# A change to a kernel

A Trainium2 kernel in Tile for eight cores. Each change is traced through the code before it is run; then its result is given, and at the end why.

## The inputs

From the reference program:

~~~python
D_MODEL = 1024
BATCH = 1
SEQ = 2048
DEPTH = 1
CHUNK = 64
RWKV_HEADS = 16
RWKV_HEAD_DIM = 64
RWKV_WIDTH = RWKV_HEADS * RWKV_HEAD_DIM
DECAY_LORA = 64
ICLR_LORA = 64
S5_GROUPS = 32
S5_GROUP_DIM = 16
S5_WIDTH = S5_GROUPS * S5_GROUP_DIM
S5_STATE = 64
SHIFT_WIDTH = 3 * RWKV_WIDTH + DECAY_LORA + ICLR_LORA
IN_WIDTH = SHIFT_WIDTH + RWKV_WIDTH + 2 * S5_WIDTH + 2 * D_MODEL
SPLIT_POINTS = (SHIFT_WIDTH,
                SHIFT_WIDTH + RWKV_WIDTH,
                SHIFT_WIDTH + RWKV_WIDTH + S5_WIDTH,
                SHIFT_WIDTH + RWKV_WIDTH + 2 * S5_WIDTH,
                SHIFT_WIDTH + RWKV_WIDTH + 2 * S5_WIDTH + D_MODEL)
RWKV_SPLITS = (RWKV_WIDTH, 2 * RWKV_WIDTH, 3 * RWKV_WIDTH, 3 * RWKV_WIDTH + DECAY_LORA)
RMS_EPS = 1e-6
LNX_EPS = 64e-5
DT_MIN = 1e-3
DT_MAX = 1e-1
kernel_name = 'rwkv7_s5_gated_hybrid_block'
_first_inputs = setup_float32
_narrow_inputs = setup_float32
~~~

The reference program's inputs, by name, type and shape, before any split over the cores:

~~~text
x: bfloat16 [1, 2048, 1024]
norm_g: bfloat16 [1, 1024]
w_in: bfloat16 [1, 1024, 7296]
mu_shift: bfloat16 [1, 3200]
w0: bfloat16 [1, 1024]
w_up: bfloat16 [1, 64, 1024]
a0: bfloat16 [1, 1024]
a_up: bfloat16 [1, 64, 1024]
k_k: bfloat16 [1, 1024]
k_a: bfloat16 [1, 1024]
r_k: bfloat16 [1, 16, 64]
lnx_g: bfloat16 [1, 1024]
lnx_b: bfloat16 [1, 1024]
lam_re: bfloat16 [1, 32, 64]
lam_im: bfloat16 [1, 32, 64]
log_dt: bfloat16 [1, 32]
b_re: bfloat16 [1, 32, 64, 16]
b_im: bfloat16 [1, 32, 64, 16]
c_re: bfloat16 [1, 32, 16, 64]
c_im: bfloat16 [1, 32, 16, 64]
d_skip: bfloat16 [1, 32, 16]
w_glu: bfloat16 [1, 512, 1024]
b_glu: bfloat16 [1, 1024]
p_a: bfloat16 [1, 1024, 1024]
p_b: bfloat16 [1, 512, 1024]
w_out: bfloat16 [1, 1024, 1024]
final_g: bfloat16 [1024]
~~~

## The kernel

This version passes the check below. Parts that the changes do not touch are left out, as marked.

~~~python
import math
import numpy as np
import ml_dtypes
from concourse import mybir
import concourse.bass as bass
BF = mybir.dt.bfloat16
F32 = mybir.dt.float32
I32 = mybir.dt.int32
A = mybir.AluOpType
AF = mybir.ActivationFunctionType
W8 = ("core_a", "core_b", "hbm")
GROUP = [list(range(8))]
CDEC = math.exp(-0.5)
def input_shard_spec():
    return {
        "w0": (None, W8), "a0": (None, W8), "k_k": (None, W8), "k_a": (None, W8),
        "r_k": (None, W8, None), "lnx_g": (None, W8), "lnx_b": (None, W8),
        "w_up": (None, None, W8), "a_up": (None, None, W8),
        "lam_re": (None, W8, None), "lam_im": (None, W8, None), "log_dt": (None, W8),
        "b_re": (None, W8, None, None), "b_im": (None, W8, None, None),
        "c_re": (None, W8, None, None), "c_im": (None, W8, None, None),
        "d_skip": (None, W8, None),
    }
def _consts():
# ... lines 25 to 27 left out
    def add(name, a):
        nonlocal pos
        a = np.asarray(a, np.float32)
        cols[name] = (pos, pos + a.shape[1])
        parts.append(a)
        pos += a.shape[1]
# ... lines 34 to 36 left out
    def two(m):
        return np.concatenate([m, m], 0)
# ... lines 39 to 55 left out
    add("J9", np.tile(np.arange(9.0), (128, 1)))
    return cols, np.concatenate(parts, 1).astype(ml_dtypes.bfloat16)
def kernel(tc, ins, outs):
    nc = tc.nc
    out = outs[0]
    V, S, G, T, SY = nc.vector, nc.scalar, nc.gpsimd, nc.tensor, nc.sync
    from contextlib import ExitStack
    st = ExitStack()
    with st:
        cp = st.enter_context(tc.sbuf_pool(name="cp", bufs=1))
        wk = st.enter_context(tc.sbuf_pool(name="wk", bufs=2))
        ps = st.enter_context(tc.psum_pool(name="ps", bufs=1))
        pid = nc.partition_id()
        def mm_ps(name, shape=(128, 512), dt=F32):
            return ps.tile(list(shape), dt, name=name, tag="mm", bufs=2)
        def ym_ps(name, shape=(128, 512), dt=F32):
            return ps.tile(list(shape), dt, name=name, tag="ym", bufs=1)
        def wk_ps(name, shape=(128, 8, 64), dt=F32):
            return ps.tile(list(shape), dt, name=name, tag="wkp", bufs=1)
        def tl_ps(name, shape=(128, 512), dt=F32):
            return ps.tile(list(shape), dt, name=name, tag="ym", bufs=1)
        nhalf = cp.tile([128, 16], F32, name="nhalf")
        G.memset(nhalf[:], -0.5)
        ones64 = cp.tile([128, 64], F32, name="ones64")
        G.memset(ones64[:], 1.0)
        cols, cdata = _consts()
        cdram = nc.inline_tensor(cdata, name="kconst")
        ct = cp.tile([128, cdata.shape[1]], BF, name="ct")
        x = ins["x"]
        w_in = ins["w_in"][0]
        xo = wk.tile([128, 2, 1024], BF, name="xo", tag="gt", bufs=1)
        gcol = cp.tile([128, 8], BF, name="gcol")
        for hf in range(2):
            for bb in range(2):
                (SY if bb == 0 else S).dma_start(out=xo[64 * bb:64 * bb + 64, hf, :], in_=x[0, bass.ds(pid * 64 + 1024 * hf + 512 * bb, 64), :])
            if hf == 0:
                S.dma_start(out=ct[:], in_=cdram[:, :])
                SY.dma_start(out=gcol[:], in_=ins["norm_g"][0].rearrange("(k p) -> p k", p=128))
        def C(n):
            a, b_ = cols[n]
            return ct[:, a:b_]
        names = ["mu_r", "mu_k", "mu_v", "mu_x", "w0", "a0", "k_k", "k_a", "r_k", "lnx_g", "lnx_b"]
        NP = len(names)
        pbf = cp.tile([128, NP], BF, name="pbf")
        mu = ins["mu_shift"][0]
        wp = {}
        def load_w(n, src):
            wp[n] = cp.tile([128, 8, 128], BF, name=f"w_{n}")
            SY.dma_start(out=wp[n][:], in_=src.rearrange("(k p) c -> p k c", p=128))
        def load_p(n):
            src = ins[n][0]
            if n == "r_k":
                src = src.rearrange("h n -> (h n)")
            i = names.index(n)
            SY.dma_start(out=pbf[:, i:i + 1], in_=src.unsqueeze(1))
        def load_pw(n, base):
            load_w(n, w_in[:, bass.ds(pid * 128 + base, 128)])
        wup = cp.tile([128, 128], BF, name="wup")
        aup = cp.tile([128, 128], BF, name="aup")
# ... lines 115 to 117 left out
        SY.dma_start(out=pbf[:, 0:3], in_=mu[0:3072].rearrange("(i c) -> c i", i=3)[bass.ds(pid * 128, 128), :])
        SY.dma_start(out=pbf[:, 3:4], in_=mu[3072:3200].unsqueeze(1))
        load_pw("k", 1024)
        SY.dma_start(out=wup[0:64, :], in_=ins["w_up"][0])
        SY.dma_start(out=aup[64:128, :], in_=ins["a_up"][0])
# ... lines 123 to 129 left out
        wp["u"] = cp.tile([128, 8, 128], BF, name="w_u")
        SY.dma_start(out=wp["u"][:, :, 0:64], in_=w_in[:, bass.ds(pid * 64 + 4224, 64)].rearrange("(k p) c -> p k c", p=128))
        G.tensor_copy(wp["u"][:, :, 64:128], wp["u"][:, :, 0:64])
        pf = cp.tile([128, NP], F32, name="pf")
# ... lines 134 to 136 left out
        def P(n):
            i = names.index(n)
            return pf[:, i:i + 1]
        bonesR = cp.tile([128, 128], BF, name="bonesR")
        V.tensor_scalar(bonesR[:], C("bones"), P("r_k"), 1.0, op0=A.mult, op1=A.mult)
        pd = cp.tile([128, 8], F32, name="pd")
        V.tensor_scalar(pd[:, 0:4], pf[:, 0:4], -1.0, 1.0, op0=A.mult, op1=A.add)
        V.tensor_scalar(pd[:, 4:6], pf[:, 4:6], 0.5, 0.0, op0=A.mult, op1=A.add)
        V.tensor_scalar(pd[:, 6:7], P("k_a"), 0.5, 0.0, op0=A.mult, op1=A.add)
        V.tensor_scalar(pd[:, 7:8], P("k_a"), -0.5, 1.0, op0=A.mult, op1=A.add)
        def s5_setup():
            sp = st.enter_context(tc.sbuf_pool(name="s5", bufs=1))
            sc = sp
            scr = wk.tile([128, 2056], F32, name="scr", tag="gt", bufs=1)
            used = [1028]
            def tl(n, shape, dt=F32):
                if n in ("tab", "rho", "xl"):
                    return sp.tile(shape, dt, name=n)
                sz = int(np.prod(shape[1:]))
                w = sz if dt != BF else (sz + 1) // 2
                o = used[0]
                used[0] += w
                assert used[0] <= 2056, (n, used[0])
                v = scr[0:shape[0], o:o + w]
                if dt != F32:
                    v = v.bitcast(dt)[:, 0:sz]
                dims = shape[1:]
                if len(dims) == 2:
                    v = v.rearrange("p (a b) -> p a b", a=dims[0])
                elif len(dims) == 3:
                    v = v.rearrange("p (a b c) -> p a b c", a=dims[0], b=dims[1])
                return v
            lr = tl("lr", [128, 4], BF)
            li = tl("li", [128, 4], BF)
# ... lines 171 to 173 left out
            for h in range(2):
                sl = slice(64 * h, 64 * h + 64)
                SY.dma_start(out=lr[sl], in_=ins["lam_re"][0].rearrange("g p -> p g"))
                SY.dma_start(out=li[sl], in_=ins["lam_im"][0].rearrange("g p -> p g"))
                a, b_ = ("b_re", "b_im") if h == 0 else ("b_im", "b_re")
                SY.dma_start(out=br[sl, 0], in_=ins[a][0].rearrange("g p h -> p g h"))
                SY.dma_start(out=br[sl, 1], in_=ins[b_][0].rearrange("g p h -> p g h"))
                a, b_ = ("c_re", "c_im") if h == 0 else ("c_im", "c_re")
                SY.dma_start(out=cr[:, 0, sl], in_=ins[a][0].rearrange("g h p -> (g h) p"))
                SY.dma_start(out=cr[:, 1, sl], in_=ins[b_][0].rearrange("g h p -> (g h) p"))
            SY.dma_start(out=ld[:], in_=ins["log_dt"][0].partition_broadcast(128))
            dsk = tl("dsk", [128, 4], BF)
# ... lines 186 to 195 left out
            J = C("J9").unsqueeze(1).to_broadcast([128, 4, 9])
# ... lines 197 to 203 left out
            def sincos(ph, ki, r):
                V.tensor_scalar(ki, ph, 1 / (2 * math.pi), 0.0, op0=A.mult, op1=A.add)
                V.scalar_tensor_tensor(out=r, in0=ki, scalar=-2 * math.pi, in1=ph, op0=A.mult, op1=A.add)
                V.tensor_scalar(r, r, -3.1415925, 3.1415925, op0=A.max, op1=A.min)
# ... lines 208 to 213 left out
            io = wk.tile([128, 257], I32, name="io", tag="s5x", bufs=1)
            G.iota(io[:], pattern=[[1, 257]], base=0, channel_multiplier=0)
            iof = wk.tile([128, 257], F32, name="iof", tag="ma", bufs=1)
# ... lines 217 to 250 left out
            Y = tl("Y", [128, 2, 4, 16])
# ... lines 252 to 268 left out
            X = scr[:, 128:256].rearrange("p (a b c) -> p a b c", a=2, b=4)
# ... lines 270 to 273 left out
            def cmul(o, a, pa, b_, pb, n, shape, sgn):
                ta = wk.tile(shape, F32, name=n + "a", tag="s5f", bufs=2)
                tb = wk.tile(shape, F32, name=n + "b", tag="s5f", bufs=2)
                G.tensor_tensor(ta[:], a, pa, op=A.mult)
                V.tensor_tensor(tb[:], b_, pb, op=A.mult)
                V.tensor_tensor(o, ta[:], tb[:], op=(A.add if sgn > 0 else A.subtract))
# ... lines 280 to 282 left out
            CA = sc.tile([128, 4, 16, 16], BF, name="CA")
# ... lines 284 to 286 left out
            M2 = sc.tile([128, 4, 8, 16], BF, name="M2")
            cmul(M2[:], X[:, 1].unsqueeze(2).to_broadcast(sh8), pw[:, 1, :, 1:9].unsqueeze(3).to_broadcast(sh8),
                 X[:, 0].unsqueeze(2).to_broadcast(sh8), pw[:, 0, :, 1:9].unsqueeze(3).to_broadcast(sh8), "m2", sh8, -1)
            Wa = wk.tile([128, 2, 4, 8, 16], BF, name="Wa", tag="e2", bufs=3)
# ... lines 291 to 297 left out
            Wr = wk.tile([128, 2, 4, 8, 16], BF, name="Wr", tag="e2", bufs=3)
            for l in range(8):
                G.tensor_copy(Wr[:, :, :, l, :], Wa[:, :, :, 7 - l, :])
            W = sc.tile([128, 2, 4, 128], BF, name="Wl")
# ... lines 302 to 306 left out
            Bp = wk.tile([128, 4, 15, 16], BF, name="Bp", tag="m2", bufs=2)
# ... lines 308 to 313 left out
            D = sc.tile([128, 4, 128], BF, name="Dm")
# ... lines 315 to 322 left out
            rho = sc.tile([128, 4], F32, name="rho")
            V.tensor_copy(rho[:], mag[:, :, 8])
            xl = sc.tile([128, 4, 1], F32, name="xl")
            return dict(xl=xl, CA=CA, M2=M2, W=W, D=D, rho=rho, tab=tab)
        s5 = {}
        def s5_half(hf, uT):
            if not s5:
                s5.update(s5_setup())
            us = nc.dram_tensor(f"us{hf}", [8, 16, 4, 128], BF)
            for g in range(4):
                SY.dma_start(out=us[:, :, g, :].rearrange("l h c -> h l c"), in_=uT[16 * g:16 * g + 16])
            uU = wk.tile([128, 4, 128], BF, name="uU", tag="uU", bufs=1)
# ... lines 335 to 340 left out
            ra = wk.tile([128, 4, 128], F32, name="ra", tag="s5f", bufs=2)
# ... lines 342 to 345 left out
            rb = wk.tile([128, 4, 128], F32, name="rb", tag="s5f", bufs=2)
            V.tensor_tensor(rb[:], w2[:], tab[:, 0, :, c0 + 1:c0 + 129], op=A.mult)
            V.tensor_tensor(ra[:], ra[:], rb[:], op=A.add)
            xs_ = wk.tile([128, 4, 129], F32, name="xs", tag="s5x", bufs=1)
# ... lines 350 to 353 left out
            for g in range(4):
                V.tensor_tensor_scan(out=xs_[:, g, 1:129], data0=s5["rho"][:, g:g + 1].to_broadcast([128, 128]),
                                     data1=ra[:, g], initial=xs_[:, g, 0:1], op0=A.mult, op1=A.add)
            s5["xs"] = s5["xl"]
            G.tensor_copy(s5["xl"][:], xs_[:, :, 128:129])
            xc = wk.tile([128, 2, 4, 128], BF, name="xc", tag="m2", bufs=2)
            G.tensor_tensor(xc[:, 0], xs_[:, :, 0:128], tab[:, 1, :, c0:c0 + 128], op=A.mult)
            G.tensor_tensor(xc[:, 1], xs_[:, :, 0:128], tab[:, 0, :, c0:c0 + 128], op=A.mult)
            yp = tl_ps("yp", (128, 4, 128))
            for g in range(4):
                T.matmul(yp[:, g], lhsT=s5["CA"][:, g, 8:16].rearrange("p l h -> p (l h)"), rhs=xc[:, 0, g], start=True, stop=False)
                T.matmul(yp[:, g], lhsT=s5["M2"][:, g].rearrange("p l h -> p (l h)"), rhs=xc[:, 1, g], start=False, stop=False)
                T.matmul(yp[:, g], lhsT=s5["D"][:, g], rhs=uU[:, g], start=False, stop=True)
            xh = wk.tile([128, 512], F32, name="xh", tag="s5f", bufs=2)
            ypf = yp[:].rearrange("p g c -> p (g c)")
            S.activation(xh[:], ypf, AF.Copy, scale=0.5)
            s_ = wk.tile([128, 512], F32, name="s_", tag="s5f", bufs=2)
            S.activation(s_[:], xh[:], AF.Square)
            V.tensor_scalar(s_[:], s_[:], 4 * 0.044715, 1.0, op0=A.mult, op1=A.add)
            V.tensor_tensor(s_[:], s_[:], xh[:], op=A.mult)
            S.activation(s_[:], s_[:], AF.Tanh, scale=2 * math.sqrt(2 / math.pi))
            yg = wk.tile([128, 4, 128], BF, name="yg", tag="uU", bufs=1)
            V.scalar_tensor_tensor(out=yg[:].rearrange("p g c -> p (g c)"), in0=s_[:], scalar=1.0, in1=xh[:], op0=A.add, op1=A.mult)
            ys = nc.dram_tensor(f"ys{hf}", [8, 16, 4, 128], BF)
            SY.dma_start(out=ys[:].rearrange("l h g c -> (l h) g c"), in_=yg[:])
            yT = wk.tile([128, 8, 128], BF, name="yT", tag="e2", bufs=3)
            for d in range(2):
                for g in range(4):
                    o = 64 * d + 16 * g
                    SY.dma_start(out=yT[o:o + 16], in_=ys[:, :, g, :].rearrange("l h c -> h l c"))
            yr = wk.tile([128, 8, 2, 64], BF, name="yr", tag="e2", bufs=3)
            for bb in range(2):
                G.tensor_copy(yr[:, :, bb, :].rearrange("p s (c l) -> p l s c", l=8),
                              yT[:, :, 64 * bb:64 * bb + 64].rearrange("p l (s c) -> p l s c", s=8))
            return yr
        def rsq_bcast(sq, scale, addv, floor, n, mm_ps=mm_ps):
            cpv = mm_ps(n + "c", (128, 8))
            for tt in range(4):
                T.matmul(cpv[:, 2 * tt:2 * tt + 2], lhsT=sq[:, 128 * tt:128 * tt + 128], rhs=C("hsel"), start=True, stop=True)
            rn = wk.tile([128, 8], F32, name=n + "rn", tag=n + "rn", bufs=2)
            if floor is not None:
                V.tensor_scalar(rn[:], cpv[:], floor, 0.0, op0=A.max, op1=A.add)
            else:
                V.tensor_scalar(rn[:], cpv[:], scale, addv, op0=A.mult, op1=A.add)
            G.tensor_tensor(rn[:], rn[:], nhalf[:, 0:8], op=A.pow)
            rb_ = wk.tile([128, 8, 64], BF, name=n + "rb", tag=n + "rsb", bufs=1)
            G.tensor_copy(rb_[:], rn[:].unsqueeze(2).to_broadcast([128, 8, 64]))
            bp = mm_ps(n + "b")
            rbf = rb_[:].rearrange("p a b -> p (a b)")
            for tt in range(4):
                T.matmul(bp[:, 128 * tt:128 * tt + 128], lhsT=rbf[:, 128 * tt:128 * tt + 128], rhs=C("ident"), start=True, stop=True)
            return bp
        TAGS = {"sk": ("t1", 3), "kr": ("t1", 3), "sq": ("t1", 3), "ysq": ("y", 3), "tg": ("t1", 3), "bb": ("t1", 3), "ic": ("ic", 1),
                "kh": ("kh", 1), "kk": ("kk", 1), "X0": ("X0", 2), "X": ("X", 4), "T": ("T", 2), "Z1": ("Z", 3),
# ... lines 408 to 410 left out
        def bt(n, shape=(128, 512), dt=BF, bufs=2):
            tag, bufs = TAGS.get(n, (n, 2))
            return wk.tile(list(shape), dt, name=n, tag=tag, bufs=bufs)
        HS = (slice(0, 64), slice(64, 128))
        state = dict(q={})
        hTs = []
        hs = cp.tile([128, 4, 8, 64], BF, name="hs")
        def own_hT():
            for hf in range(2):
                ss = wk.tile([128, 1], F32, name="ss", tag="ss", bufs=2)
                rs = wk.tile([128, 1], F32, name="rs", tag="rs", bufs=2)
                jk = wk.tile([128, 1024], BF, name="jk", tag="e2", bufs=3)
# ... lines 423 to 425 left out
                xs = wk.tile([128, 1024], BF, name="xsn", tag="e2", bufs=3)
# ... lines 427 to 433 left out
        def gather_h(b):
            hg = wk.tile([128, 8, 512], BF, name="hg", tag="hg", bufs=2)
            with tc.collective(replica_groups=GROUP, shared_outs=[hg[:]], sems=1) as cc:
                (recv,) = cc.sems
                inc = cc.remote_dma_broadcast_einops(hg[:], hs[:, b].rearrange("p k f -> p (k f)"), remote_sem=recv, repeat="R p f -> S p R f")
                cc.wait_inc(recv, inc, acquire=[hg[:]])
            hv = hg[:].rearrange("p r (k f) -> p k r f", k=8)
            return [hv[:, k] for k in range(8)]
        def proj(hT, n, N=512):
            p_ = mm_ps("p" + n, (128, N))
            for k in range(8):
                T.matmul(p_[:], lhsT=wp[n][:, k, :], rhs=hT[k], start=(k == 0), stop=(k == 7))
            return p_
        def block(b, hT, uT, ya):
            z = {}
            for i, n in enumerate(("x", "k", "r", "v")):
                mi = {"r": 0, "k": 1, "v": 2, "x": 3}[n]
                p_ = proj(hT, n)
                q = wk.tile([128, 513], BF, name="q" + n, tag="q", bufs=2)
                if b == 0:
                    G.memset(q[:, 0:1], 0.0)
                else:
                    G.tensor_copy(q[:, 0:1], state["q"][n][:])
                S.activation(q[:, 1:513], p_[:], AF.Copy, scale=pf[:, mi:mi + 1])
                cy = wk.tile([128, 1], BF, name="cy" + n, tag="cy" + n, bufs=2)
# ... lines 459 to 462 left out
            S.activation(z["x"][0:64], z["x"][0:64], AF.Tanh)
            pw_ = mm_ps("pw")
            T.matmul(pw_[:], lhsT=wup[:], rhs=z["x"][:], start=True, stop=True)
            thw = bt("thw", dt=F32)
            S.activation(thw[:], pw_[:], AF.Tanh, bias=pd[:, 4:5], scale=0.5)
            pa_ = mm_ps("pa")
            T.matmul(pa_[:], lhsT=aup[:], rhs=z["x"][:], start=True, stop=True)
            tha = bt("tha", dt=F32)
            S.activation(tha[:], pa_[:], AF.Tanh, bias=pd[:, 5:6], scale=0.5)
            cum = thw[:].rearrange("p (c t) -> p c t", c=8)
            for c in range(8):
                V.tensor_tensor_scan(out=cum[:, c, :], data0=ones64[:], data1=thw[:, 64 * c:64 * c + 64], initial=0.0, op0=A.add, op1=A.add)
            Pt = bt("Pt", (128, 8, 66))
            G.memset(Pt[:, :, 1:2], 1.0)
# ... lines 477 to 479 left out
            PC = bt("PC", (128, 8), F32)
            S.activation(PC[:], cum[:, :, 63], AF.Exp, scale=-CDEC / 2)
            dP = bt("dP", (128, 8, 64))
            G.tensor_tensor(dP[:], C("I2").unsqueeze(1).to_broadcast([128, 8, 64]), PC[:].unsqueeze(2).to_broadcast([128, 8, 64]), op=A.mult)
            gp = proj(hT, "ga")
            tg = bt("tg")
            S.activation(tg[:], gp[:], AF.Tanh, scale=0.5)
            gg = bt("gg")
            V.scalar_tensor_tensor(out=gg[:], in0=tg[:], scalar=1.0, in1=gp[:], op0=A.add, op1=A.mult)
            up = proj(hT, "u")
            o = uT[:, :, 64 * (b % 2):64 * (b % 2) + 64].rearrange("p l c -> p c l")
            S.activation(o, up[:].rearrange("p (c l) -> p c l", l=8), AF.Copy)
            ic = bt("ic")
            G.tensor_scalar(ic[:], tha[:], 0.5, 0.5, op0=A.mult, op1=A.add)
            sk = bt("sk")
            S.activation(sk[:], tha[:], AF.Identity, scale=pd[:, 6:7], bias=pd[:, 7:8])
# ... lines 496 to 505 left out
            AR = bt("AR", (128, 8, 128))
# ... lines 507 to 517 left out
            for n, src, rhs in (("Vc", v8(z["v"]), lambda h, c: C("C2")[HS[h], :]),
                                ("Kh", Kt[:], lambda h, c: dP[HS[h], c, :]),
                                ("Bh", Bt[:], lambda h, c: dP[HS[h], c, :]),
                                ("At", AR[:, :, 0:64], lambda h, c: C("nI2")[HS[h], :])):
                p_ = wk_ps(n + "p")
                for c in range(8):
                    for h in range(2):
                        T.matmul(p_[HS[h], c, :], lhsT=src[HS[h], c, :], rhs=rhs(h, c), start=True, stop=True)
                tm[n] = bt("t" + n, (128, 8, 64))
                S.activation(tm[n][:], p_[:], AF.Copy)
            NB = bt("NB", (128, 8, 128))
            KB = bt("KB", (128, 8, 128))
            for dst, src in ((NB, Bt), (KB, Kt)):
                for q4 in range(2):
                    p_ = wk_ps("sc", (128, 4, 128))
                    for c in range(4):
                        for h in range(2):
                            T.matmul(p_[HS[h], c, :], lhsT=src[HS[h], 4 * q4 + c, :], rhs=AR[HS[h], 4 * q4 + c, :], start=True, stop=True)
                    V.tensor_tensor(dst[:, 4 * q4:4 * q4 + 4, :], p_[:], C("smask").unsqueeze(1).to_broadcast([128, 4, 128]), op=A.mult)
            XP = ps.tile([128, 8, 64], F32, name="XP", tag="XP", bufs=1)
            TP = ps.tile([128, 8, 64], F32, name="TP", tag="TP", bufs=1)
            Xm = bt("X", (128, 8, 64))
            Tm = bt("T", (128, 8, 64))
            CQ = (range(0, 4), range(4, 8))
            CS = (slice(0, 4), slice(4, 8))
# ... lines 543 to 547 left out
            for q in range(2):
                X0 = bt("X0", (128, 4, 64))
                V.tensor_tensor(X0[:], NB[:, CS[q], 0:64], C("m1").unsqueeze(1).to_broadcast(sh4), op=A.mult)
                V.tensor_tensor(Xm[:, CS[q], :], X0[:], C("I2").unsqueeze(1).to_broadcast(sh4), op=A.add)
                for c in CQ[q]:
# ... lines 553 to 557 left out
            for m in (2, 4, 8, 16, 32):
                zp = ps.tile([128, 8, 64], F32, name="zz", tag="zz", bufs=1)
                Xn = bt("X", (128, 8, 64))
                Tn = bt("T", (128, 8, 64)) if m != 32 else None
                for q in range(2):
                    for c in CQ[q]:
                        for h in range(2):
                            T.matmul(zp[HS[h], c, :], lhsT=NB[HS[h], c, 0:64], rhs=Tm[HS[h], c, :], start=True, stop=True)
                    Z1 = bt("Z1", (128, 4, 64))
                    V.tensor_tensor(Z1[:], zp[:, CS[q], :], C(f"z{m}").unsqueeze(1).to_broadcast(sh4), op=A.mult)
# ... lines 568 to 571 left out
                        S.activation(Tn[:, CS[q], :], TP[:, CS[q], :], AF.Copy)
                    for c in CQ[q]:
                        for h in range(2):
                            T.matmul(XP[HS[h], c, :], lhsT=Z1[HS[h], c % 4, :], rhs=Xm[HS[h], c, :], start=False, stop=True, skip_group_check=True)
                    S.activation(Xn[:, CS[q], :], XP[:, CS[q], :], AF.Copy)
                Xm, Tm = Xn, Tn
            p_ = wk_ps("wt")
            for c in range(8):
                for h in range(2):
                    T.matmul(p_[HS[h], c, :], lhsT=tm["At"][HS[h], c, :], rhs=Xm[HS[h], c, :], start=True, stop=True)
            WT = bt("WT", (128, 8, 64))
            S.activation(WT[:], p_[:], AF.Copy)
            p_ = wk_ps("lv")
            for c in range(8):
                for h in range(2):
                    T.matmul(p_[HS[h], c, :], lhsT=KB[HS[h], c, 0:64], rhs=tm["Vc"][HS[h], c, :], start=True, stop=True)
            LV = bt("LV", (128, 8, 64))
            S.activation(LV[:], p_[:], AF.Copy)
            return locals()
        def back(L):
            b, Xm, LV, WT, tm, PC, AR, KB, NB, rk, z, gg, ya = (L[n] for n in "b Xm LV WT tm PC AR KB NB rk z gg ya".split())
            if b == 0:
                Sb = wk.tile([128, 64], BF, name="Sb", tag="Sb", bufs=17)
                Sf = wk.tile([128, 64], F32, name="Sf", tag="Sf", bufs=3)
                G.memset(Sb[:], 0.0)
                G.memset(Sf[:], 0.0)
                state["S"] = (Sb, Sf)
            Ss, Us = [], []
            chp = ps.tile([128, 8, 64], F32, name="chp", tag="ch", bufs=1)
            for c in range(8):
                Sb, Sf = state["S"]
                Ss.append(Sb)
                pu = chp[:, 2 * c % 8, :]
                for h in range(2):
                    T.matmul(pu[HS[h], :], lhsT=Xm[HS[h], c, :], rhs=LV[HS[h], c, :], start=True, stop=False)
                for h in range(2):
                    T.matmul(pu[HS[h], :], lhsT=WT[HS[h], c, :], rhs=Sb[HS[h], :], start=False, stop=True)
                U = wk.tile([128, 64], BF, name="U", tag="U", bufs=9)
                S.activation(U[:], pu, AF.Copy)
                Us.append(U)
                pss = chp[:, (2 * c + 1) % 8, :]
                for h in range(2):
                    T.matmul(pss[HS[h], :], lhsT=tm["Kh"][HS[h], c, :], rhs=tm["Vc"][HS[h], c, :], start=True, stop=False)
                for h in range(2):
                    T.matmul(pss[HS[h], :], lhsT=tm["Bh"][HS[h], c, :], rhs=U[HS[h], :], start=False, stop=True)
                Sb2 = wk.tile([128, 64], BF, name="Sb", tag="Sb", bufs=17)
                Sf2 = wk.tile([128, 64], F32, name="Sf", tag="Sf", bufs=3)
                V.scalar_tensor_tensor(out=Sb2[:], in0=Sf[:], scalar=PC[:, c:c + 1], in1=pss, op0=A.mult, op1=A.add)
                V.scalar_tensor_tensor(out=Sf2[:], in0=Sf[:], scalar=PC[:, c:c + 1], in1=pss, op0=A.mult, op1=A.add)
                state["S"] = (Sb2, Sf2)
            yp = ym_ps("yy", (128, 8, 64))
            for c in range(8):
                for h in range(2):
                    o = yp[HS[h], c, :]
                    T.matmul(o, lhsT=Ss[c][HS[h], :], rhs=AR[HS[h], c, 64:128], start=True, stop=False)
                    T.matmul(o, lhsT=tm["Vc"][HS[h], c, :], rhs=KB[HS[h], c, 64:128], start=False, stop=False)
                    T.matmul(o, lhsT=Us[c][HS[h], :], rhs=NB[HS[h], c, 64:128], start=False, stop=True)
            y0 = bt("y0")
            S.activation(y0[:], yp[:].rearrange("p c t -> p (c t)"), AF.Copy)
            ysq = bt("ysq")
            V.tensor_tensor(ysq[:], y0[:], y0[:], op=A.mult)
            rb2 = rsq_bcast(ysq, 1.0 / 64, 64e-5, None, "ln", ym_ps)
            y1 = bt("y1")
            V.tensor_tensor(y1[:], y0[:], rb2[:], op=A.mult)
            bp = ym_ps("bon")
            T.matmul(bp[:], lhsT=bonesR[:], rhs=rk[:], start=True, stop=True)
            bv = bt("bv")
            V.tensor_tensor(bv[:], z["v"][:], bp[:], op=A.mult)
            y2 = bt("y2")
            yav = ya[:, :, b % 2, :]
            v3 = lambda t_: t_[:].rearrange("p (s f) -> p s f", s=8)
            if b == 3:
                V.scalar_tensor_tensor(out=y2[:], in0=y1[:], scalar=P("lnx_g"), in1=bv[:], op0=A.mult, op1=A.add)
                V.scalar_tensor_tensor(out=yav, in0=v3(y2), scalar=P("lnx_b"), in1=v3(gg), op0=A.add, op1=A.mult)
            else:
                S.activation(y2[:], y1[:], AF.Identity, scale=P("lnx_g"), bias=P("lnx_b"))
                G.tensor_tensor(y2[:], y2[:], bv[:], op=A.add)
                G.tensor_tensor(yav, v3(y2), v3(gg), op=A.mult)
        tw = {}
        def own_gates():
            sgd = nc.dram_tensor("sgd", [128, 20, 256], BF)
            m0 = 0
            for tag, nm in (("bigC", 4), ("bigA", 8), ("bigB", 8)):
                wm = cp.tile([128, 8, 128 * nm], BF, name="wm" + tag, tag=tag)
                SY.dma_start(out=wm[:], in_=w_in[:, 4736 + 128 * m0:4736 + 128 * (m0 + nm)].rearrange("(k p) c -> p k c", p=128))
                for mm in range(nm):
                    m = m0 + mm
                    if m % 2 == 0:
                        p_ = tl_ps("pm", (128, 2, 256))
                    for k in range(8):
                        T.matmul(p_[:, m % 2, :], lhsT=wm[:, k, 128 * mm:128 * mm + 128], rhs=hs[:, :, k, :], start=(k == 0), stop=(k == 7))
                    if m % 2 == 1:
                        sg = wk.tile([128, 2, 256], BF, name="sg", tag="sgs", bufs=2)
                        S.activation(sg[:], p_[:], AF.Tanh, scale=0.5)
                        if m < 4:
                            V.scalar_tensor_tensor(out=sg[:], in0=sg[:], scalar=1.0, in1=p_[:], op0=A.add, op1=A.mult)
                        SY.dma_start(out=sgd[:, m - 1:m + 1, :], in_=sg[:])
                m0 += nm
            return sgd
        def tail_weights():
            pa_w = cp.tile([128, 8, 1024], BF, name="pa_w", tag="bigA")
            SY.dma_start(out=pa_w[:], in_=ins["p_a"][0].rearrange("(k p) c -> p k c", p=128))
            wo_w = cp.tile([128, 8, 1024], BF, name="wo_w", tag="bigB")
            SY.dma_start(out=wo_w[:], in_=ins["w_out"][0].rearrange("(k p) c -> p k c", p=128))
            wg = cp.tile([128, 4, 1024], BF, name="wg", tag="bigC")
            SY.dma_start(out=wg[:], in_=ins["w_glu"][0].rearrange("(k p) c -> p k c", p=128))
            pb = cp.tile([128, 4, 1024], BF, name="pb", tag="pb")
            SY.dma_start(out=pb[:], in_=ins["p_b"][0].rearrange("(k p) c -> p k c", p=128))
            bg = cp.tile([128, 128], BF, name="bg")
            G.memset(bg[:], 0.0)
            SY.dma_start(out=bg[0:8, :], in_=ins["b_glu"][0].rearrange("(m c) -> m c", m=8))
            fg = cp.tile([128, 1024], BF, name="fg", tag="fg")
            SY.dma_start(out=fg[:], in_=ins["final_g"][:].partition_broadcast(128))
            tw.update(pa=pa_w, wo=wo_w, wg=wg, pb=pb, bg=bg, fg=fg)
        def a2a(src, n):
            ev = wk.tile([128, 8, 128], BF, name=n, tag="e2", bufs=3)
            with tc.collective(replica_groups=GROUP, shared_outs=[ev[:]], sems=1) as cc:
                (recv,) = cc.sems
                inc = cc.remote_dma_broadcast_einops(ev[:], src, remote_sem=recv, rearrange="R p S f -> S p R f")
                cc.wait_inc(recv, inc, acquire=[ev[:]])
            return ev
        def glu(ev, sg, hf):
            tp_ = tl_ps if hf == 0 else mm_ps
            G.tensor_copy(ev[64:128, 0:8:2, :], ev[64:128, 1:8:2, :])
            tsl = slice(128 * hf, 128 * hf + 128)
            t2 = wk.tile([128, 4, 128], BF, name="t2", tag="t2", bufs=2)
            t3 = wk.tile([128, 4, 128], BF, name="t3", tag="t2", bufs=2)
            for half in (1, 0):
                p_ = tp_("pg", (128, 4, 128))
                for m in range(4):
                    c0 = 512 * half + 128 * m
                    for k in range(4):
                        T.matmul(p_[:, m, :], lhsT=tw["wg"][:, k, c0:c0 + 128], rhs=ev[:, 2 * k, :], start=(k == 0), stop=False)
                    T.matmul(p_[:, m, :], lhsT=tw["bg"][:], rhs=C("ident")[:, 4 * half + m:4 * half + m + 1].to_broadcast([128, 128]), start=False, stop=True)
                if half:
                    S.activation(t2[:], p_[:], AF.Tanh, scale=0.5)
                else:
                    V.scalar_tensor_tensor(out=t3[:], in0=t2[:], scalar=1.0, in1=p_[:], op0=A.add, op1=A.mult)
            yb = wk.tile([128, 4, 128], BF, name="yb", tag="t2", bufs=2)
            V.tensor_tensor(yb[:], t3[:], sg[:, 0:4, :], op=A.mult)
            mb = wk.tile([128, 8, 128], BF, name="mb", tag="mb", bufs=1)
            for q in range(2):
                p_ = tp_("ppb", (128, 4, 128))
                for m in range(4):
                    c0 = 512 * q + 128 * m
                    for k in range(4):
                        T.matmul(p_[:, m, :], lhsT=tw["pb"][:, k, c0:c0 + 128], rhs=yb[:, k, :], start=(k == 0), stop=(k == 3))
                V.scalar_tensor_tensor(out=mb[:, 4 * q:4 * q + 4, :], in0=sg[:, 12 + 4 * q:16 + 4 * q, :], scalar=1.0, in1=p_[:], op0=A.add, op1=A.mult)
            return mb
        def tail(ev, mb, sg, hf):
            tp_ = tl_ps if hf == 0 else mm_ps
            tsl = slice(128 * hf, 128 * hf + 128)
            mg = wk.tile([128, 8, 128], BF, name="mg", tag="m2", bufs=2)
            ma = wk.tile([128, 4, 128], F32, name="ma", tag="ma", bufs=1)
            for q in range(2):
                p_ = tp_("ppa", (128, 4, 128))
                for m in range(4):
                    c0 = 512 * q + 128 * m
                    for k in range(8):
                        T.matmul(p_[:, m, :], lhsT=tw["pa"][:, k, c0:c0 + 128], rhs=ev[:, k, :], start=(k == 0), stop=(k == 7))
                V.scalar_tensor_tensor(out=ma[:], in0=sg[:, 4 + 4 * q:8 + 4 * q, :], scalar=1.0, in1=p_[:], op0=A.add, op1=A.mult)
                V.scalar_tensor_tensor(out=mg[:, 4 * q:4 * q + 4, :], in0=ma[:], scalar=2.0, in1=mb[:, 4 * q:4 * q + 4, :], op0=A.mult, op1=A.add)
            xres = wk.tile([128, 1024], BF, name="xres", tag="e2", bufs=3)
            for bb in range(2):
                SY.dma_start(out=xres[64 * bb:64 * bb + 64, :], in_=x[0, bass.ds(pid * 64 + 1024 * hf + 512 * bb, 64), :])
            xr = []
            s2 = wk.tile([128, 2], F32, name="s2", tag="s2", bufs=2)
            for q in range(2):
                p_ = tp_("pwo")
                for k in range(8):
                    T.matmul(p_[:], lhsT=mg[:, k, :], rhs=tw["wo"][:, k, 512 * q:512 * q + 512], start=(k == 0), stop=(k == 7))
                x2 = wk.tile([128, 512], F32, name="x2", tag="s5f", bufs=2)
                V.scalar_tensor_tensor(out=x2[:], in0=p_[:], scalar=0.125, in1=xres[:, 512 * q:512 * q + 512], op0=A.mult, op1=A.add)
                jk = wk.tile([128, 512], BF, name="jk2", tag="e2", bufs=3)
                S.activation(jk[:], x2[:], AF.Square, accum_out=s2[:, q:q + 1])
                xr.append(x2)
            s3 = wk.tile([128, 1], F32, name="s3", tag="s3", bufs=2)
            V.tensor_tensor(s3[:], s2[:, 0:1], s2[:, 1:2], op=A.add)
            V.tensor_scalar(s3[:], s3[:], 1.0 / 1024, 1e-6, op0=A.mult, op1=A.add)
            G.tensor_tensor(s3[:], s3[:], nhalf[:, 0:1], op=A.pow)
            o_ = wk.tile([128, 1024], BF, name="o_", tag="m2", bufs=2)
            for q in range(2):
                V.scalar_tensor_tensor(out=o_[:, 512 * q:512 * q + 512], in0=xr[q][:], scalar=s3[:], in1=tw["fg"][:, 512 * q:512 * q + 512], op0=A.mult, op1=A.mult)
            for q in range(2):
                gt = wk.tile([128, 8, 512], BF, name="gt", tag="gt", bufs=1)
                with tc.collective(replica_groups=GROUP, shared_outs=[gt[:]], sems=1) as cc:
                    (recv,) = cc.sems
                    inc = cc.remote_dma_broadcast_einops(gt[:], o_[:, 512 * q:512 * q + 512], remote_sem=recv, repeat="R p f -> S p R f")
                    cc.wait_inc(recv, inc, acquire=[gt[:]])
                for bb in range(2):
                    o = 1024 * hf + 512 * bb
                    SY.dma_start(out=out[0, o:o + 512, 512 * q:512 * q + 512].rearrange("(r p) f -> p r f", p=64), in_=gt[64 * bb:64 * bb + 64])
        own_hT()
        hT = {0: gather_h(0), 1: gather_h(1)}
        for tag in ("bigC", "bigA", "bigB", "pb", "fg"):
            hold = cp.tile([128, 1], BF, name="hold", tag=tag)
            G.tensor_copy(hold[:], hT[1][0][:, 0, 0:1])
        sgd = None
        for hf in range(2):
            uT = wk.tile([128, 8, 128], BF, name="uT", tag="uT", bufs=1)
            ya = wk.tile([128, 8, 2, 64], BF, name="ya", tag="ya", bufs=2)
            for b in (2 * hf, 2 * hf + 1):
                L = block(b, hT[b], uT, ya)
                if b < 2:
                    hT[b + 2] = gather_h(b + 2)
                if b == 0:
                    sgd = own_gates()
                    tail_weights()
                if b == 1:
                    s5.update(s5_setup())
                if b % 2:
                    yr = s5_half(hf, uT)
                    evs = a2a(yr[:].rearrange("p s b f -> p s (b f)"), "evs")
                if b == 2:
                    finish0()
                if b == 3:
                    sg = wk.tile([128, 20, 128], BF, name="sgh", tag="sgh", bufs=1)
                    SY.dma_start(out=sg[:], in_=sgd[:, :, 128 * hf:128 * hf + 128])
                    mb = glu(evs, sg, hf)
                back(L)
            eva = a2a(ya[:].rearrange("p s b f -> p s (b f)"), "eva")
            if hf == 0:
                def finish0(evs=evs, eva=eva):
                    sg = wk.tile([128, 20, 128], BF, name="sgh", tag="sgh", bufs=1)
                    SY.dma_start(out=sg[:], in_=sgd[:, :, 0:128])
                    tail(eva, glu(evs, sg, 0), sg, 0)
            else:
                tail(eva, mb, sg, 1)
~~~

## The check

Each version is built for the chip and then run in the instruction-level simulator with its race detector on. The run must end, and the outputs must be finite and agree with the reference within bounds. A version can fail by a data race, a semaphore race, a deadlock, NaN or inf, wrong values, a read of memory that it has not written, or a refusal by the build. The simulator fills memory that was never written with NaN and refuses most reads of bytes that still belong to an earlier tile. Tile gives a tile its slot at its first write; tiles of one tag take their slots in the order in which the code first writes them, while other ready work may be reordered; a deadlock over slots is found when the kernel is built.

## Change 1, to the kernel above

~~~diff
--- before.py
+++ after.py
@@ -83,7 +83,7 @@
         ct = cp.tile([128, cdata.shape[1]], BF, name="ct")
         x = ins["x"]
         w_in = ins["w_in"][0]
-        xo = wk.tile([128, 2, 1024], BF, name="xo", tag="gt", bufs=1)
+        xo = wk.tile([128, 2, 1024], BF, name="xo", tag="hg", bufs=2)
         gcol = cp.tile([128, 8], BF, name="gcol")
         for hf in range(2):
             for bb in range(2):
@@ -147,7 +147,7 @@
         def s5_setup():
             sp = st.enter_context(tc.sbuf_pool(name="s5", bufs=1))
             sc = sp
-            scr = wk.tile([128, 2056], F32, name="scr", tag="gt", bufs=1)
+            scr = cp.tile([128, 2048], F32, name="scr", tag="bigC")
             used = [1028]
             def tl(n, shape, dt=F32):
                 if n in ("tab", "rho", "xl"):
@@ -156,7 +156,7 @@
                 w = sz if dt != BF else (sz + 1) // 2
                 o = used[0]
                 used[0] += w
-                assert used[0] <= 2056, (n, used[0])
+                assert used[0] <= 2048, (n, used[0])
                 v = scr[0:shape[0], o:o + w]
                 if dt != F32:
                     v = v.bitcast(dt)[:, 0:sz]
@@ -376,12 +376,12 @@
             V.scalar_tensor_tensor(out=yg[:].rearrange("p g c -> p (g c)"), in0=s_[:], scalar=1.0, in1=xh[:], op0=A.add, op1=A.mult)
             ys = nc.dram_tensor(f"ys{hf}", [8, 16, 4, 128], BF)
             SY.dma_start(out=ys[:].rearrange("l h g c -> (l h) g c"), in_=yg[:])
-            yT = wk.tile([128, 8, 128], BF, name="yT", tag="e2", bufs=3)
+            yT = wk.tile([128, 8, 128], BF, name="yT", tag="yt", bufs=2)
             for d in range(2):
                 for g in range(4):
                     o = 64 * d + 16 * g
                     SY.dma_start(out=yT[o:o + 16], in_=ys[:, :, g, :].rearrange("l h c -> h l c"))
-            yr = wk.tile([128, 8, 2, 64], BF, name="yr", tag="e2", bufs=3)
+            yr = wk.tile([128, 8, 2, 64], BF, name="yr", tag="yt", bufs=2)
             for bb in range(2):
                 G.tensor_copy(yr[:, :, bb, :].rearrange("p s (c l) -> p l s c", l=8),
                               yT[:, :, 64 * bb:64 * bb + 64].rearrange("p l (s c) -> p l s c", s=8))
@@ -467,7 +467,7 @@
             S.activation(thw[:], pw_[:], AF.Tanh, bias=pd[:, 4:5], scale=0.5)
             pa_ = mm_ps("pa")
             T.matmul(pa_[:], lhsT=aup[:], rhs=z["x"][:], start=True, stop=True)
-            tha = bt("tha", dt=F32)
+            tha = bt("tha")
             S.activation(tha[:], pa_[:], AF.Tanh, bias=pd[:, 5:6], scale=0.5)
             cum = thw[:].rearrange("p (c t) -> p c t", c=8)
             for c in range(8):
@@ -525,8 +525,8 @@
                         T.matmul(p_[HS[h], c, :], lhsT=src[HS[h], c, :], rhs=rhs(h, c), start=True, stop=True)
                 tm[n] = bt("t" + n, (128, 8, 64))
                 S.activation(tm[n][:], p_[:], AF.Copy)
-            NB = bt("NB", (128, 8, 128))
-            KB = bt("KB", (128, 8, 128))
+            NB = bt("NB", (128, 8, 128), bufs=3)
+            KB = bt("KB", (128, 8, 128), bufs=3)
             for dst, src in ((NB, Bt), (KB, Kt)):
                 for q4 in range(2):
                     p_ = wk_ps("sc", (128, 4, 128))
@@ -575,13 +575,13 @@
                             T.matmul(XP[HS[h], c, :], lhsT=Z1[HS[h], c % 4, :], rhs=Xm[HS[h], c, :], start=False, stop=True, skip_group_check=True)
                     S.activation(Xn[:, CS[q], :], XP[:, CS[q], :], AF.Copy)
                 Xm, Tm = Xn, Tn
-            p_ = wk_ps("wt")
+            p_ = ps.tile([128, 8, 64], F32, name="wt", tag="zz", bufs=1)
             for c in range(8):
                 for h in range(2):
                     T.matmul(p_[HS[h], c, :], lhsT=tm["At"][HS[h], c, :], rhs=Xm[HS[h], c, :], start=True, stop=True)
             WT = bt("WT", (128, 8, 64))
             S.activation(WT[:], p_[:], AF.Copy)
-            p_ = wk_ps("lv")
+            p_ = ps.tile([128, 8, 64], F32, name="lv", tag="zz", bufs=1)
             for c in range(8):
                 for h in range(2):
                     T.matmul(p_[HS[h], c, :], lhsT=KB[HS[h], c, 0:64], rhs=tm["Vc"][HS[h], c, :], start=True, stop=True)
@@ -649,9 +649,10 @@
                 G.tensor_tensor(yav, v3(y2), v3(gg), op=A.mult)
         tw = {}
         def own_gates():
-            sgd = nc.dram_tensor("sgd", [128, 20, 256], BF)
             m0 = 0
             for tag, nm in (("bigC", 4), ("bigA", 8), ("bigB", 8)):
+                if tag == "bigA":
+                    yield
                 wm = cp.tile([128, 8, 128 * nm], BF, name="wm" + tag, tag=tag)
                 SY.dma_start(out=wm[:], in_=w_in[:, 4736 + 128 * m0:4736 + 128 * (m0 + nm)].rearrange("(k p) c -> p k c", p=128))
                 for mm in range(nm):
@@ -667,7 +668,6 @@
                             V.scalar_tensor_tensor(out=sg[:], in0=sg[:], scalar=1.0, in1=p_[:], op0=A.add, op1=A.mult)
                         SY.dma_start(out=sgd[:, m - 1:m + 1, :], in_=sg[:])
                 m0 += nm
-            return sgd
         def tail_weights():
             pa_w = cp.tile([128, 8, 1024], BF, name="pa_w", tag="bigA")
             SY.dma_start(out=pa_w[:], in_=ins["p_a"][0].rearrange("(k p) c -> p k c", p=128))
@@ -691,7 +691,7 @@
                 cc.wait_inc(recv, inc, acquire=[ev[:]])
             return ev
         def glu(ev, sg, hf):
-            tp_ = tl_ps if hf == 0 else mm_ps
+            tp_ = mm_ps
             G.tensor_copy(ev[64:128, 0:8:2, :], ev[64:128, 1:8:2, :])
             tsl = slice(128 * hf, 128 * hf + 128)
             t2 = wk.tile([128, 4, 128], BF, name="t2", tag="t2", bufs=2)
@@ -719,7 +719,7 @@
                 V.scalar_tensor_tensor(out=mb[:, 4 * q:4 * q + 4, :], in0=sg[:, 12 + 4 * q:16 + 4 * q, :], scalar=1.0, in1=p_[:], op0=A.add, op1=A.mult)
             return mb
         def tail(ev, mb, sg, hf):
-            tp_ = tl_ps if hf == 0 else mm_ps
+            tp_ = mm_ps
             tsl = slice(128 * hf, 128 * hf + 128)
             mg = wk.tile([128, 8, 128], BF, name="mg", tag="m2", bufs=2)
             ma = wk.tile([128, 4, 128], F32, name="ma", tag="ma", bufs=1)
@@ -753,7 +753,7 @@
             for q in range(2):
                 V.scalar_tensor_tensor(out=o_[:, 512 * q:512 * q + 512], in0=xr[q][:], scalar=s3[:], in1=tw["fg"][:, 512 * q:512 * q + 512], op0=A.mult, op1=A.mult)
             for q in range(2):
-                gt = wk.tile([128, 8, 512], BF, name="gt", tag="gt", bufs=1)
+                gt = wk.tile([128, 8, 512], BF, name="gt", tag="hg", bufs=2)
                 with tc.collective(replica_groups=GROUP, shared_outs=[gt[:]], sems=1) as cc:
                     (recv,) = cc.sems
                     inc = cc.remote_dma_broadcast_einops(gt[:], o_[:, 512 * q:512 * q + 512], remote_sem=recv, repeat="R p f -> S p R f")
@@ -766,34 +766,39 @@
         for tag in ("bigC", "bigA", "bigB", "pb", "fg"):
             hold = cp.tile([128, 1], BF, name="hold", tag=tag)
             G.tensor_copy(hold[:], hT[1][0][:, 0, 0:1])
-        sgd = None
-        for hf in range(2):
-            uT = wk.tile([128, 8, 128], BF, name="uT", tag="uT", bufs=1)
-            ya = wk.tile([128, 8, 2, 64], BF, name="ya", tag="ya", bufs=2)
-            for b in (2 * hf, 2 * hf + 1):
-                L = block(b, hT[b], uT, ya)
-                if b < 2:
-                    hT[b + 2] = gather_h(b + 2)
-                if b == 0:
-                    sgd = own_gates()
-                    tail_weights()
-                if b == 1:
-                    s5.update(s5_setup())
-                if b % 2:
-                    yr = s5_half(hf, uT)
-                    evs = a2a(yr[:].rearrange("p s b f -> p s (b f)"), "evs")
-                if b == 2:
-                    finish0()
-                if b == 3:
-                    sg = wk.tile([128, 20, 128], BF, name="sgh", tag="sgh", bufs=1)
-                    SY.dma_start(out=sg[:], in_=sgd[:, :, 128 * hf:128 * hf + 128])
-                    mb = glu(evs, sg, hf)
-                back(L)
-            eva = a2a(ya[:].rearrange("p s b f -> p s (b f)"), "eva")
-            if hf == 0:
-                def finish0(evs=evs, eva=eva):
-                    sg = wk.tile([128, 20, 128], BF, name="sgh", tag="sgh", bufs=1)
-                    SY.dma_start(out=sg[:], in_=sgd[:, :, 0:128])
-                    tail(eva, glu(evs, sg, 0), sg, 0)
-            else:
-                tail(eva, mb, sg, 1)
+        sgd = nc.dram_tensor("sgd", [128, 20, 256], BF)
+        def load_sg(hf):
+            sg = wk.tile([128, 20, 128], BF, name="sgh", tag="sgh", bufs=1)
+            SY.dma_start(out=sg[:], in_=sgd[:, :, 128 * hf:128 * hf + 128])
+            return sg
+        uT, ya, evs, eva = [], [], [], []
+        for b in range(4):
+            hf = b // 2
+            if b % 2 == 0:
+                uT.append(wk.tile([128, 8, 128], BF, name="uT", tag="uT", bufs=1))
+                ya.append(wk.tile([128, 8, 2, 64], BF, name="ya", tag="ya", bufs=2))
+            L = block(b, hT[b], uT[hf], ya[hf])
+            if b < 2:
+                hT[b + 2] = gather_h(b + 2)
+            if b == 0:
+                gates = own_gates()
+                next(gates)
+                with tc.high_priority(-900):
+                    for _ in gates:
+                        pass
+                tail_weights()
+            if b == 1:
+                s5.update(s5_setup())
+            if b % 2:
+                yr = s5_half(hf, uT[hf])
+                evs.append(a2a(yr[:].rearrange("p s b f -> p s (b f)"), "evs"))
+            if b == 3:
+                with tc.high_priority(-1500):
+                    sg = load_sg(0)
+                    tail(eva[0], glu(evs[0], sg, 0), sg, 0)
+                sg = load_sg(1)
+                mb = glu(evs[1], sg, 1)
+            back(L)
+            if b % 2:
+                eva.append(a2a(ya[hf][:].rearrange("p s b f -> p s (b f)"), "eva"))
+        tail(eva[1], mb, sg, 1)
~~~

### Trace

1. The hunks, in order.
   - `xo` moves from tag `gt` (1 slot) to `hg` (2 slots).
   - `scr` moves from `wk` tag `gt` to `cp` tag `bigC`, and shrinks from 2056 to 2048 words.
   - The `tl` assert follows, to 2048.
   - `yT` and `yr` move from `e2` to a new tag `yt` with 2 slots.
   - `tha` becomes bfloat16.
   - `NB` and `KB` pass `bufs=3`.
   - `wt` and `lv` move from PSUM tag `wkp` to `zz`.
   - `own_gates` becomes a generator with one `yield`, and `sgd` is created outside it.
   - `glu` and `tail` always take `mm_ps`.
   - `gt` moves to `hg`.
   - The driver loop is flattened: `finish0` becomes a half-0 tail at b = 3 under `tc.high_priority(-1500)`, and the `bigA`/`bigB` gates run under `tc.high_priority(-900)`.

2. `xo` and `gt` in `hg`. `xo` is 2·1024·2 = 4096 bytes per partition, and `hg` and `gt` are 8·512·2 = 8192, so the slot does not grow. The order of first writes is `xo`, hg0, hg1, hg2, hg3, then four `gt`. hg0 takes the second slot and hg1 waits for `xo`, which feeds the hidden `own_hT`. hg2 is gathered after `block(0)` in the code and waits for an older tile whose readers are already issued. The first `gt` needs the slot of hg2 or hg3, whose printed readers `proj` belong to blocks 2 and 3, and both blocks precede the b = 3 tail. No cycle appears in this tag.

3. `scr` in `bigC`. `cp` is opened with `bufs=1`, and none of the `bigC` tiles passes its own `bufs`, so the tag has one slot. Sizes: `wmbigC` is 8·512·2 = 8192 bytes, `wg` is 4·1024·2 = 8192, and `scr` is 2048·4 = 8192. All three fit. The order of first writes is the question.
   - Before the loop: `hold`, by `G.tensor_copy(hold[:], ...)`.
   - b = 0, `next(gates)`: the first trip writes `wmbigC`.
   - b = 0, `tail_weights()`: `wg = cp.tile([128, 8...` is in fact `[128, 4, 1024]`, tag `bigC`, written by `SY.dma_start(out=wg[:], ...)`.
   - b = 1, `s5.update(s5_setup())`: `scr = cp.tile([128, 2048], F32, name="scr", tag="bigC")`, written by the setup loads such as `SY.dma_start(out=lr[sl], ...)`, where `lr` is a slice of `scr`.
   So the order is `hold`, `wmbigC`, `wg`, `scr`.

4. Can `scr` get its slot when it needs it? It must wait until every reader of `wg` is done. `wg` is read as `lhsT=tw["wg"][:, k, c0:c0 + 128]` in `glu`, and nowhere else. `glu` is called twice, both at b = 3: `glu(evs[0], sg, 0)` and `glu(evs[1], sg, 1)`. The same matmul has `rhs=ev[:, 2 * k, :]`, so the first call needs `evs[0]`.
   - `evs[0]` is the receive tile of `a2a(yr...)` at b = 1.
   - `yr` comes from `s5_half(0, uT[0])`.
   - `s5_half` reads `s5["CA"]`, `s5["M2"]`, `s5["D"]` and `s5["rho"]`.
   - `rho` is written by `V.tensor_copy(rho[:], mag[:, :, 8])` and `M2` by a `cmul` whose inputs include `X = scr[:, 128:256]`. `M2` therefore depends on `scr` in a printed line.
   The chain closes: `scr` waits for the release of `wg`, the release waits for `glu`, `glu` waits for `evs[0]`, `evs[0]` waits for `M2`, and `M2` waits for `scr`.

5. Can the order be otherwise, so that `scr` comes before `wg`? The `if not s5:` guard in `s5_half` cannot call the setup earlier, since `s5_half` first runs at b = 1. `tail_weights()` stands outside the `with tc.high_priority(-900)` block, and it is traced at b = 0. Tiles of one tag are first written in code order, so a delay of the `wg` load would also delay `scr` behind it. In the code before the change `scr` sat in `gt`, behind only `xo`, and the `gt` tiles came later; that tag had no such loop. The cycle is a consequence of this hunk on any schedule.

6. The assert `used[0] <= 2048`. The counter starts at 1028, and several `tl` calls are in left-out lines (171 to 173, 186 to 195 and others). The total cannot be formed, and the old bound of 2056 does not say what is used. If the total lay in 2049 to 2056, the Python assert would stop the build before scheduling. The printed lines do not show that.

7. `yt`. `yT` and `yr` are 8·128·2 = 2048 bytes each, so two slots cost 4096, while the `gt` tag (8224 bytes) vanishes from `wk`. For half 1, `yT` takes the slot of the first `yT`, read by the earlier copies. `yr` waits for the first `a2a` to send. Both are earlier in the code.

8. `tha`, `NB` and `KB`. `tha` is written by an activation, then read by `G.tensor_scalar` and an `Identity` activation; bfloat16 in SBUF is accepted by both, and the rounding is of the size of the other bfloat16 intermediates. In `bt`, `tag, bufs = TAGS.get(n, (n, 2))` overwrites the argument, so `bufs=3` has no effect; any `TAGS` entry for these names is in lines left out.

9. `wt` and `lv` in `zz`: both are `[128, 8, 64]` F32, 2 KiB, one bank as before. The last `zp` is read by the `Z1` products before `wt` starts, and `wt` is read by the `WT` copy before `lv`. Bank total: mm 2, ym 1, wkp 1, XP 1, TP 1, zz 1, ch 1, which is 8, the number the Trainium skill gives on its PSUM page. The matmuls there use `start=True, stop=True`, so no partial sum is left open when the bank changes hands.

10. The generator. `sgd` is assigned before the loop calls `own_gates`, so the closure finds it. The `yield` falls at m = 4, which is even, so no `p_` pair is cut. `for _ in gates` runs `bigA` and `bigB` to the end before `tail_weights` writes `pa_w` and `wo_w`. `sgd` rows 0 to 19 are all written before `load_sg`.

11. The b = 3 tail. `e2` then holds evs0, eva0 and evs1 in three slots; `xres` takes the slot of evs0 after `glu(evs[0], ...)`, and `jk2` that of eva0 after the `ppa` matmuls. `sgh` and `mb` have one slot each; the half-1 tiles follow readers of half 0 that are earlier in the code. These close, apart from the cycle in step 4, which stops `evs[0]` itself.

12. Weighing. The loop over the single `bigC` slot holds on every schedule and does not rest on an unseen line. The assert of step 6 would be met earlier but is only possible. The forecast is that the build finds instructions waiting for each other over the slot of `wg` and `scr`.

Verdict before the run: it deadlocks (chance of passing: 3 in 100).

### Result

The version deadlocked.

~~~text
concourse.bass_interp.DeadlockException: Deadlock detected!
Tile scr_1892 (needed by I-1906, InstMemset from kernel.py::186) is waiting for a slot of tag 'bigC' of pool 'cp' (bufs=1); all of that tag's slots are held by wg_1061.
Tile sgh_4051 (needed by I-4052, InstDMACopy from kernel.py::772) is waiting for a slot of tag 'sgh' (without tag= or offset=, a tile's tag is its name) of pool 'wk' (bufs=1); all of that tag's slots are held by sgh_3840.
Tile zv_3212 (needed by I-3213, InstTensorScalarPtr from kernel.py::462) is waiting for a slot of tag 'zv' (without tag= or offset=, a tile's tag is its name) of pool 'wk' (bufs=2); all of that tag's slots are held by zv_1327, zv_2402.
Tile AR_3290 (needed by I-3292, InstTensorTensor from kernel.py::508) is waiting for a slot of tag 'AR' (without tag= or offset=, a tile's tag is its name) of pool 'wk' (bufs=2); all of that tag's slots are held by AR_1405, AR_2480.
Tile pu_3253 (needed by I-3254, InstMatmult from kernel.py::445) is waiting for a slot of tag 'mm' of pool 'ps' (bufs=2); all of that tag's slots are held by pga_3240, pv_3198.
Tile gg_3251 (needed by I-3252, InstTensorScalarPtr from kernel.py::488) is waiting for a slot of tag 'gg' (without tag= or offset=, a tile's tag is its name) of pool 'wk' (bufs=2); all of that tag's slots are held by gg_1366, gg_2441.
Tile rk_3299 (needed by I-3300, InstTensorTensor from kernel.py::516) is waiting for a slot of tag 'rk' (without tag= or offset=, a tile's tag is its name) of pool 'wk' (bufs=2); all of that tag's slots are held by rk_1414, rk_2489.
Tile U_2978 (needed by I-2979, InstActivation from kernel.py::610) is waiting for a slot of tag 'U' (without tag= or offset=, a tile's tag is its name) of pool 'wk' (bufs=9); all of that tag's slots are held by U_2147, U_2161, U_2175, U_2189, U_2203, U_2217, U_2231, U_2245, U_2964.
If the tiles on a line above must be live at the same time, raise bufs= for their tag or give some of them another tag.
[cut]
~~~

## Trying a fix

Steps 3 to 5 found this fault: `scr_1892` waits for the single `bigC` slot that `wg_1061` holds until `glu`. The other lines of the message, which is cut, are likely its followers. A repair must write `scr` before `wg`; moving one call does so.

~~~diff
--- before.py
+++ after.py
@@ -787,7 +787,7 @@
                     for _ in gates:
                         pass
-                tail_weights()
             if b == 1:
                 s5.update(s5_setup())
+                tail_weights()
             if b % 2:
                 yr = s5_half(hf, uT[hf])
~~~

The order in `bigC` becomes `hold`, `wmbigC`, `scr`, `wg`. `scr` waits only for the first four gate groups, and `wg` only for the setup, whose results lie in other tiles. Every user of `tw` runs at b = 3, and `bigA` and `bigB` keep their order. No space is added. The risk is a second fault that the deadlock hid, in the lowered-priority tail or in the collective buffers now in `hg`; the printed orders show none. Chance of passing: 84 in 100.

The patched version passed the check.

The run confirms that the order `hold`, `wmbigC`, `scr`, `wg` builds and passes; it was not run on a chip, and no hunk was tested alone. The patch cures the fault. It gives up tracing the tail loads at b = 0; by the same rule, moving the `wg` load alone would break the cycle. "A repair must write `scr` before `wg`" is too strict: a separate tag for `scr`, or a second `bigC` slot, would also break the cycle if SBUF has room. "Every user of `tw` runs at b = 3" is false: `tail(eva[1], mb, sg, 1)` stands after the loop.

## Why change 1 failed

The deciding rule is given in the check: a tile takes its slot at its first write, and tiles of one tag are first written in code order. With one slot, a tile that the release of its predecessor depends on can never be written.

In the passing kernel `scr` sat in `gt`, between `xo` and the late `gt` tiles, so `wg` could hold `bigC` to the end.

On a chip. The build stops while the instructions are being ordered, so no program exists and nothing reaches a chip.

The trace in hindsight. The forecast was right, and steps 3 to 5 decided it.

One false quotation, put right in its own sentence: step 3 has "`wg = cp.tile([128, 8...`"; the code has `[128, 4, 1024]`, and 4·1024·2 is the 8192 bytes that the step uses.

Step 6's doubt about the assert is settled: `scr` and much later instructions were traced, so the counter stayed within 2048. That doubt rested on left-out lines, as the step said. The edits of steps 2 and 7 to 11 stand in the patched version, which passed; none of them was tested alone.

To carry over. When a tile moves to a one-slot tag, list that tag's tiles in code order of first write and check, for the moved tile and for the tile behind it, that no use of the tile in front needs anything computed from the tile that waits.
